# A change to a kernel

A Trainium2 kernel in Tile. Each change is traced through the code before it is run; then its result is given, and at the end why.

## The inputs

From the reference program:

~~~python
D_MODEL = 2048
BATCH = 1
SEQ = 512
DEPTH = 1
D_MIX = D_MODEL
D_CONV = D_MIX // 2
CONV_WIDTH = 3
N_HEADS = 8
HEAD_DIM = 128
D_ATTN = N_HEADS * HEAD_DIM
N_KV_HEADS = 2
GQA_GROUP = N_HEADS // N_KV_HEADS
D_KV = N_KV_HEADS * HEAD_DIM
N_BRANCH = 3
CMP_LEN = 32
CMP_STRIDE = 16
CMP_HIDDEN = 256
SLC_LEN = 64
N_SLC = 16
WINDOW = 512
Q_BLOCK = 128
ROPE_THETA = 10000.0
D_FF = 4 * D_MODEL
EPS = 1e-6
FORCE_BONUS = 1e4
D_IN = 3 * D_CONV + D_ATTN + 2 * N_BRANCH * D_KV + N_BRANCH * N_HEADS
kernel_name = "hybrid_shortconv_nsa_adaln_block"
_drawn_inputs = setup_inputs
def setup_inputs(seed: int = 0) -> dict:
    key = jax.random.key(seed)
    ks = jax.random.split(key, 24)
    f32 = jnp.float32
    def nrm(k, shape, s):
        return jax.random.normal(k, shape, f32) * s
    L = DEPTH
    return {
        "x": nrm(ks[0], (BATCH, SEQ, D_MODEL), 1.0),
        "c": nrm(ks[1], (BATCH, D_MODEL), 1.0),
        "w_ada": nrm(ks[2], (L, D_MODEL, 6 * D_MODEL), 0.5 * D_MODEL ** -0.5),
        "b_ada": nrm(ks[3], (L, 6 * D_MODEL), 0.02),
        "norm1_g": 1.0 + nrm(ks[4], (L, D_MODEL), 0.02),
        "w_in": nrm(ks[5], (L, D_MODEL, D_IN), D_MODEL ** -0.5),
        "conv_w": nrm(ks[6], (L, CONV_WIDTH, D_CONV), CONV_WIDTH ** -0.5),
        "conv_b": nrm(ks[7], (L, D_CONV), 0.02),
        "cmp_pe_k": nrm(ks[8], (L, CMP_LEN, HEAD_DIM), 0.1),
        "cmp_pe_v": nrm(ks[9], (L, CMP_LEN, HEAD_DIM), 0.1),
        "cmp_w1_k": nrm(ks[10], (L, CMP_LEN * HEAD_DIM, CMP_HIDDEN), (CMP_LEN * HEAD_DIM) ** -0.5),
        "cmp_w2_k": nrm(ks[11], (L, CMP_HIDDEN, HEAD_DIM), CMP_HIDDEN ** -0.5),
        "cmp_w1_v": nrm(ks[12], (L, CMP_LEN * HEAD_DIM, CMP_HIDDEN), (CMP_LEN * HEAD_DIM) ** -0.5),
        "cmp_w2_v": nrm(ks[13], (L, CMP_HIDDEN, HEAD_DIM), CMP_HIDDEN ** -0.5),
        "gnorm_conv_g": 1.0 + nrm(ks[14], (L, D_CONV), 0.02),
        "gnorm_attn_g": 1.0 + nrm(ks[15], (L, D_ATTN), 0.02),
        "w_out": nrm(ks[16], (L, D_MIX, D_MODEL), D_MIX ** -0.5),
        "norm2_g": 1.0 + nrm(ks[17], (L, D_MODEL), 0.02),
        "w_ff1": nrm(ks[18], (L, D_MODEL, D_FF), D_MODEL ** -0.5),
        "w_ff2": nrm(ks[19], (L, D_FF, D_MODEL), D_FF ** -0.5),
        "normf_g": 1.0 + nrm(ks[20], (D_MODEL,), 0.02),
    }
def setup_inputs(seed=0):
    import zlib
    import numpy as np
    out = dict(_drawn_inputs(seed))
    spreads = {}
    factors = {'norm1_g': 7.133,
     'conv_b': 191.53,
     'cmp_pe_k': 8.0,
     'cmp_pe_v': 13.234,
     'gnorm_conv_g': 112.316,
     'gnorm_attn_g': 109.901,
     'norm2_g': 18.091,
     'normf_g': 24.011}
    for name, (base, spread) in spreads.items():
        noise = np.random.default_rng([zlib.crc32(name.encode()), seed]).standard_normal(out[name].shape)
        drawn = base * np.exp(spread * noise) if base else spread * noise
        out[name] = __import__('jax').numpy.asarray(drawn.astype(out[name].dtype))
    for name, factor in factors.items():
        out[name] = (out[name] * factor).astype(out[name].dtype)
    return out
~~~

## The kernel

This version passes the check below. Parts that the changes do not touch are left out, as marked.

~~~python
import math
from itertools import cycle
from contextlib import ExitStack
import concourse.bass as bass
import concourse.tile as tile
from concourse import mybir
from concourse._compat import with_exitstack
F32 = mybir.dt.float32
F32R = mybir.dt.float32r
BF16 = mybir.dt.bfloat16
AF = mybir.ActivationFunctionType
OP = mybir.AluOpType
AX = mybir.AxisListType
P = 128
T = 512
D = 2048
NK = D // P
# ... lines 18 to 20 left out
NQ = T // P
# ... lines 22 to 29 left out
SHIFT = 16
VEC_W = 336 + 88
CST_W = 1281 - 1152 + 80
NMAIN = 29
NSIDE = 7
# ... lines 35 to 41 stand in the diff
LATER = 1.3
BURST = 1.0
SPARE = 2.0
# ... lines 45 to 63 stand in the diff
            setattr(self, e, Order.Engine(self, e, getattr(tc.nc, e)))
    class Engine:
        def __init__(self, order, name, real):
            self.order, self.name, self.real = order, name, real
        def __getattr__(self, op):
# ... lines 69 to 72 left out
    def extent(ap):
# ... lines 74 to 80 left out
        size = 0
        while dims and dims[0][0] <= size + 1 and len(dims) > 0:
            s, n = dims.pop(0)
            size += (n - 1) * s
        runs = 1
        for _, n in dims:
            runs *= n
        if runs > 16:
            return ap.name, ((lo, lo + size + sum((n - 1) * s for s, n in dims)),)
# ... lines 90 to 92 left out
        return ap.name, tuple((x, x + size) for x in starts)
# ... lines 94 to 102 left out
        for _, c in list(ap.ap)[1:]:
            n *= c
        return n
    def price(self, eng, op, out, ins, kw):
        n = Order.width(out)
        if "dma" in op:
            return (0.42 if eng == "sync" else 0.55), 0.0
        if eng == "tensor":
            if op == "matmul" and ins[0].name.startswith("ones"):
                return n * 0.0017, 0.2
            if op == "matmul" and ins[0].dtype == F32:
                return max(self.wide[0], n * self.wide[1]) * out.shape[0] / P, 0.2
            return (0.109 if op == "transpose" else max(0.1, n * self.pace)), 0.2
        if eng == "scalar":
            aps = len(ins) - 1
            more = 0.1 if kw.get("accum_out") is not None else 0.0
# ... lines 119 to 121 left out
        if op == "tensor_reduce":
            rows = max(Order.width(x) for x in ins)
# ... lines 124 to 133 left out
    def record(self, eng, op, real, args, kw):
        is_ap = lambda x: hasattr(x, "dep_tracking_offset")
        aps = [(k, v) for k, v in list(enumerate(args)) + list(kw.items()) if is_ap(v)]
        outs = [v for k, v in aps if k in (0, "out", "accum_out")]
        ins = [v for k, v in aps if k not in (0, "out", "accum_out")]
        x = Order.Node()
        x.i, x.eng, x.call = len(self.nodes), eng, (lambda: real(*args, **kw))
        x.cost, x.lag = self.price(eng, op, outs[0], ins, kw)
        x.cost += self.extra
        x.size = outs[0].nbytes() if "dma" in op else 0
        if outs[0].name.startswith("g"):
            x.size *= 1.3
        x.loose, x.preds, x.succs, x.born = self.loose, set(), [], []
        x.lane, x.slack, x.due = self.lane, self.slack, self.due
        read = {ap.name for ap in ins}
        for ap in outs + ins:
# ... lines 150 to 152 left out
            if name not in self.seen:
# ... lines 154 to 157 left out
                elif ap.space != bass.MemoryType.DRAM and name not in read and name not in self.outer:
# ... lines 159 to 161 left out
                    else:
                        ring = self.rings.setdefault(tag, [])
# ... lines 164 to 180 left out
        x.preds.update(self.seen[ap.name][0] for ap in outs + ins
                       if self.seen.get(ap.name) and ap.space != bass.MemoryType.DRAM)
        x.preds.discard(x.i)
        self.nodes.append(x)
    def keep(self, tile):
        self.kept.add(tile.name)
    def emit(self):
        nodes = self.nodes
        t, ideal, fixed, best = 0.0, {}, None, None
        for x in nodes:
# ... lines 191 to 193 left out
            for i in x.preds:
                nodes[i].succs.append(x.i)
        for n in range(self.passes):
# ... lines 197 to 199 left out
            ideal = {x.i: x.begin for x in nodes if x.eng == "tensor" and not x.loose}
            if n % 4 == 3:
                end = total
                for i in sorted(ideal, key=lambda i: -ideal[i]):
                    end -= nodes[i].cost
                    ideal[i] = min(ideal[i], end)
            t = total
            fixed = sorted(ideal, key=lambda i: (ideal[i], i)) if n % 2 == 0 else None
        self.total = best[0], sum(x.cost for x in nodes if x.eng == "tensor"), t
        for begin, i in best[1]:
            nodes[i].begin = begin
        prev = None
        for _, i in sorted(best[1]):
            ins = self.tc.keep_in_program_order(nodes[i].call())
            if nodes[i].born:
                if prev is not None:
                    self.tc.add_manual_dep(
                        ins.ins, prev.ins.name,
                        mybir.DependencyInfo(mybir.DependencyClass.NoSync, mybir.DependencyReason.DATA),
                        reason="slot order")
                prev = ins
    def plan(self, ideal, t, fixed):
        nodes = self.nodes
# ... lines 223 to 227 left out
        mine = sorted((n for x in nodes for n in x.born), key=lambda n: int(n.rsplit("_", 1)[1]))
        rank = {n: k for k, n in enumerate(mine)}
        for x in reversed(nodes):
            move = x.cost + x.lag if not x.size else 2.5 + x.size / Order.RATE
            x.late = min([nodes[s].late - (move if nodes[s].eng != x.eng or x.eng not in ("tensor", "vector") else x.cost)
                          for s in x.succs] + [ideal.get(x.i, t + 10.0 - x.due)])
        free = dict.fromkeys(("tensor", "vector", "scalar", "sync", "gpsimd"), 0.0)
        wire = 0.0
        ready = {e: [] for e in free}
        lanes = {}
        for i in fixed or [x.i for x in nodes if x.eng == "tensor" and not x.loose]:
            lanes.setdefault(0 if fixed else nodes[i].lane, []).append(i)
        for lane in lanes.values():
            lane.reverse()
        slots = sorted([0.0] * (self.count - len(self.outer)))
# ... lines 243 to 245 left out
        for x in nodes:
            x.left, x.ready = len(x.preds), 0.0
# ... lines 248 to 250 left out
        while len(out) < len(nodes):
            best = None
            for e in free:
                c = [(x, 0, None) for x in ready[e]]
                if e == "tensor":
                    c = [(x, -1, None) for x in ready[e]]
                    c += [(nodes[q[-1]], k, q) for k, q in lanes.items() if q and not nodes[q[-1]].left]
                for x, k, q in c:
                    at = max(free[e], x.ready + x.slack, wire - 2.0 if x.size else 0.0)
# ... lines 260 to 264 left out
                    key = (at, k, x.late, x.i)
# ... lines 266 to 270 left out
                q.pop()
            else:
                ready[e].remove(x)
            x.begin = at
            free[e] = at + x.cost
# ... lines 276 to 283 stand in the diff
                    if len(given) < len(mine):
                        given.append(max([end] + given[-1:]))
            for s in x.succs:
                y = nodes[s]
                y.left -= 1
                y.ready = max(y.ready, free[e] if e == y.eng and e in ("tensor", "vector") else end)
# ... lines 290 to 294 left out
def hybrid_layer(ctx: ExitStack, tc: tile.TileContext, a, out):
    nc = tc.nc
    PSUM = bass.MemoryType.PSUM
    consts = ctx.enter_context(tc.tile_pool(name="consts", bufs=1))
    small = ctx.enter_context(tc.tile_pool(name="small", bufs=4))
    mainp = ctx.enter_context(tc.tile_pool(name="mainp", bufs=NMAIN))
    dram = ctx.enter_context(tc.tile_pool(name="dram", bufs=1, space=bass.MemoryType.DRAM))
    front = ExitStack()
    attc = front.enter_context(tc.tile_pool(name="attc", bufs=1))
    stage = front.enter_context(tc.tile_pool(name="stage", bufs=2))
    def slot(dtype=F32, name="m"):
        return mainp.tile([P, SLOT], dtype, name=name, tag="m")
    def pair(dtype=F32, name="m"):
        return slot(dtype, name)[:, :2 * T].rearrange("p (a b) -> p a b", a=2)
# ... lines 309 to 313 left out
    vec = consts.tile([P, VEC_W], F32, name="vec")[:, :V_END]
# ... lines 315 to 318 left out
    def filler(engine, by=None):
        by = ones[:, None, :].to_broadcast([P, NQ, P]) if by is None else by
        cols = fill if len(by.shape) == 3 else fill[:, :by.shape[-1]]
        return engine.matmul(cols, ones, by, start=True, stop=True)
    tc.keep_in_program_order(nc.vector.memset(ones, 1.0))
    tc.keep_in_program_order(nc.vector.memset(eps, EPS))
    tc.keep_in_program_order(nc.scalar.activation(junk, eps, AF.Tanh))
# ... lines 326 to 332 stand in the diff
    accums = cycle([small.tile([P, T], F32, name="sacc", tag="acc2k", bufs=2) for _ in range(2)])
    kslc = [attc.tile([P, 2, 32 + T], F32R, name=f"kslc{g}") for g in range(NG)]
    vcmp = attc.tile([P, NG, 2, P], F32R, name="vcmp")
    causal = attc.tile([P, T], F32, name="causal")
# ... lines 337 to 347 left out
    class lane:
        def __init__(self, n):
            self.n = n
# ... lines 351 to 359 left out
    class floating:
        def __enter__(self):
            order.loose = True
        def __exit__(self, *_):
            order.loose = False
    def weights(src, cols=1024, spare=False, fast=False, stand=0.0):
        raw = next(wraw)[:, :cols]
        order.slack = stand
        nc.sync.dma_start(out=raw, in_=src)
        order.slack = 0.0
        wh, wl = (slot(F32R, name="sw") for _ in range(2)) if spare else next(whl)
# ... lines 371 to 373 left out
        else:
            nc.scalar.activation(wh, raw, AF.Copy)
        nc.vector.tensor_tensor(out=wl, in0=raw, in1=wh.bitcast(F32), op=OP.subtract)
        return wh, wl
    def split(dst, src):
        nc.scalar.activation(dst[:, 0], src, AF.Copy)
# ... lines 380 to 384 left out
    ident = vec[:, V_ID:V_END]
    nc.sync.dma_start(out=vec, in_=a["vec"][:, :V_END])
    ring = [slot(name="wa")[:, :1024] for _ in range(NWA)]
    lead_w = ring[:2]
    for i in range(2):
        nc.sync.dma_start(out=lead_w[i], in_=a["w_ada"][2 * M_SC1 * NK + i])
    cst = attc.tile([P, CST_W], F32, name="cst")[:, :C_END - C_CMASK]
    cmask = cst[:, :C_ROW - C_CMASK].rearrange("p (b n) -> p b n", b=NQ)
    rowv = cst[:, C_ROW - C_CMASK:]
    rot = pair(name="rot")
    cos, sin = rot[:, 0], rot[:, 1]
# ... lines 396 to 401 stand in the diff
    sc = small.tile([P, NK], F32, name="sc", bufs=1)
    nc.vector.tensor_tensor(out=sc, in0=half, in1=vec[:, V_C:V_ID], op=OP.mult)
    nc.scalar.activation(junk, half[:, 0:1], AF.Sqrt)
    first_b = small.tile([P, NK], F32, name="bg", bufs=1)
    nc.vector.scalar_tensor_tensor(out=first_b, in0=vec[:, V_BADA + M_SC1 * NK:V_BADA + M_SC1 * NK + NK], scalar=1.0,
                                   in1=vec[:, V_N1:V_N1 + NK], op0=OP.add, op1=OP.mult)
    part_done = set()
    turn = [2]
# ... lines 410 to 426 stand in the diff
                return
            c = slice(which * NK, which * NK + NK)
            v = late[:, LATE[which]]
            nc.vector.tensor_tensor(out=mod[:, c], in0=v[:, 0], in1=v[:, 1], op=OP.add)
            nc.vector.tensor_tensor(out=mod[:, c], in0=mod[:, c], in1=vec[:, V_BADA + c.start:V_BADA + c.stop],
                                    op=OP.add)
            return
        b = vec[:, V_BADA + n:V_BADA + n + 1]
        if which == M_SC1:
            nc.scalar.activation(acc[0], acc[0], AF.Identity, bias=acc[1])
            nc.scalar.activation(aff[:, k:k + 1], acc[0], AF.Identity, scale=vec[:, V_N1 + k:V_N1 + k + 1],
                                 bias=first_b[:, k:k + 1])
        else:
            nc.scalar.activation(acc[0], acc[0], AF.Identity, bias=acc[1])
            nc.scalar.activation(mod[:, n:n + 1], acc[0], AF.Identity, bias=b)
    def ada_steps(n):
        acc = halves_of(n)
        for i in range(2):
            w = ring[turn[0] % (4 if 0 in part_done else NWA)]
            turn[0] += 1
            order.slack = SLACK if n // NK not in (M_SC1, M_SH1) else 0.0
            nc.sync.dma_start(out=w, in_=a["w_ada"][2 * n + i])
            order.slack = 0.0
            dot(w, i, acc)
            order.slack = 0.0
            if i:
                bias_in(n, acc)
            yield 1.25
    def col(which, k):
        return mod[:, which * NK + k:which * NK + k + 1]
    def row_norm(bank, square, width, dst, t0=0, t1=NQ, slack=0.0, spread=0.0, table=None):
        total = bank()
        order.slack = slack
        for t in range(t0, t1):
            nc.tensor.matmul(total[:, t:t + 1], square[:, t * P:(t + 1) * P], ones[:, 0:1],
                             start=True, stop=True)
            order.slack = 0.0
        return row_bcast(bank, total[:, t0:t1], width, dst[:, t0 * P:t1 * P], spread, table)
    def row_bcast(bank, total, width, dst, spread=0.0, table=None):
        n = total.shape[-1]
        rs = small.tile([P, NQ], F32, name="rs")[:, :n]
        order.extra = TABLE if table is not None else 0.0
        nc.scalar.activation(rs, total, AF.Sqrt, scale=1.0 / width, bias=eps)
        if table is not None:
            nc.scalar.activation(junk, eps, table)
            order.nodes[-1].preds.add(order.nodes[-2].i)
        order.extra = 0.0
        nc.vector.reciprocal(rs, rs)
        ps = bank()
        order.slack = spread
        for t in range(n):
            nc.tensor.matmul(ps[:, t * P:(t + 1) * P], rs[:, t:t + 1].to_broadcast([P, P]), ident,
                             start=True, stop=True)
            order.slack = 0.0
        if dst is not None:
            nc.scalar.activation(dst, ps[:, :n * P], AF.Copy)
        return ps
    def modulate(x, k, which, sh):
        t = temp(name="tmod")[:, :x.shape[-1]]
        nc.scalar.activation(t, x, AF.Identity, scale=aff[:, which * NK + k:which * NK + k + 1],
                                 bias=col(sh, k))
        return t
    def scale_col(which, k, sc, g, n=1):
        nc.vector.scalar_tensor_tensor(out=aff[:, which * NK + k:which * NK + k + n],
                                       in0=mod[:, sc * NK + k:sc * NK + k + n], scalar=1.0,
                                       in1=vec[:, g + k:g + k + n], op0=OP.add, op1=OP.mult)
    side = proj.enter_context(tc.tile_pool(name="side", bufs=NSIDE, reuse_waits="tile"))
    spreads = [bank() for _ in range(4)]
    lead = bank()
    def across(dst, cols, slack=0.0):
        order.slack = slack
        for t in range(cols.shape[-1]):
            nc.tensor.matmul(dst[:, t * P:(t + 1) * P], cols[:, t:t + 1].to_broadcast([P, P]), ident,
                             start=t == 0, stop=True, skip_group_check=True)
            order.slack = 0.0
    for i in range(2):
        across(spreads[i], sc[:, NQ * i:NQ * i + NQ])
    for c in range(NK):
        o = c % 4 * 32
        nc.tensor.matmul(lead[o:o + 32, :P], sc[:, c:c + 1].to_broadcast([P, 32]),
                         lead_w[c // 8][:, c % 8 * P:c % 8 * P + P], start=c < 4, stop=c >= NK - 4)
    row = temp(name="row")[:, :P]
    nc.scalar.activation(row, lead[:, :P], AF.Copy, scale=1.0 / 32)
    across(spreads[2], sc[:, 2 * NQ:3 * NQ])
    nc.tensor.matmul(lead[:, P:P + 1], row, ones[:, 0:1], start=True, stop=True)
# ... lines 512 to 518 stand in the diff
            nc.scalar.activation(cs[i // 2][:, i % 2], spreads[i], AF.Copy)
# ... lines 520 to 526 stand in the diff
    def raw_tokens(k):
        if k % 2 == 0:
            nc.sync.dma_start(out=xs[k // 2], in_=a["xt"][k // 2])
# ... lines 530 to 535 stand in the diff
            nc.scalar.activation(u[:, 0], t, AF.Copy)
        nc.vector.tensor_tensor(out=u[:, 1], in0=t, in1=u[:, 0].bitcast(F32), op=OP.subtract)
        us.append(len(order.nodes) - 1)
    def squares(i):
        if 2 * i >= NU:
# ... lines 541 to 548 stand in the diff
            nc.vector.tensor_tensor(out=norm[0], in0=norm[0], in1=sq, op=OP.add)
    def root(st):
        sq = norm[0]
        nc.vector.tensor_tensor(out=sq[:, 0], in0=sq[:, 0], in1=sq[:, 1], op=OP.add)
        with floating():
            order.slack = ROOM
            for t in range(NQ):
                nc.tensor.matmul(st[:, t:t + 1], sq[:, 0, t * P:(t + 1) * P], ones[:, 0:1], start=t == 0, stop=True,
                                 skip_group_check=True)
                order.slack = 0.0
            rs = small.tile([P, NQ], F32, name="rs")
            nc.scalar.activation(rs, st[:, :NQ], AF.Sqrt, scale=1.0 / D, bias=eps)
            nc.vector.reciprocal(rs, rs)
            across(st, rs, ROOM)
        nc.scalar.activation(rb, st, AF.Copy)
    def tokens(k):
        x = xs[k // 2][:, k % 2]
        order.slack = STAND if k > NU + 1 else 0.0
        nc.vector.tensor_tensor(out=x, in0=x, in1=rb, op=OP.mult)
        order.slack = 0.0
        h = sides[k % NSIDE] if NU <= k < NU + NSIDE else pair(F32R, name="h_m")
        t = modulate(x, k, 0, M_SH1)
        nc.scalar.activation(h[:, 0], t, AF.Copy)
        return k, h, t
    def low(k, h, t):
        nc.vector.tensor_tensor(out=h[:, 1], in0=t, in1=h[:, 0].bitcast(F32), op=OP.subtract)
        hs[k] = h
    wb = small.tile([P, 16], F32, name="wb", bufs=1)
    def shifted():
        while spare[0] is None:
# ... lines 579 to 597 stand in the diff
    def rope(dst, ps):
        t = pair(name="rt")
        nc.vector.tensor_tensor(out=t[:, 0], in0=ps, in1=cos, op=OP.mult)
        yield 0.65
        nc.vector.tensor_tensor(out=t[0:64, 1], in0=ps[64:128], in1=sin[64:128], op=OP.mult)
        yield 0.65
        nc.vector.tensor_tensor(out=t[64:128, 1], in0=ps[0:64], in1=sin[0:64], op=OP.mult)
        yield 0.65
        nc.vector.tensor_tensor(out=dst, in0=t[:, 0], in1=t[:, 1], op=OP.add)
        yield 0.65
    def rope_split(dst, ps, scale):
        t = temp(name="rs2")
        yield from rope(t, ps)
        nc.scalar.activation(dst[:, 0], t, AF.Copy, scale=scale)
        yield 0.0
        nc.vector.scalar_tensor_tensor(out=dst[:, 1], in0=t, scalar=scale, in1=dst[:, 0].bitcast(F32),
                                           op0=OP.mult, op1=OP.subtract)
        yield 0.65
    kc, kwin = [], []
    def keys():
        kk = pair(name="kc")
        kc.extend(kk[:, g] for g in range(NG))
        for g in range(NG):
            yield from rope(kc[g], part[0, g])
        for g in range(NG):
# ... lines 623 to 625 left out
            for a_, b_ in zip(*pairs):
                yield a_ + b_
    def work():
        late = None
        for k in range(NU, NK):
            for w in (M_SC1, M_SH1):
                for n, cost in enumerate(ada_steps(w * NK + k)):
                    yield cost
                    if late is not None and n == 0:
                        low(*late)
                        late = None
                        yield 0.7
            late = tokens(k)
            yield 0.9
        low(*late)
        yield 0.7
        for k in range(NU):
            yield from ada_steps(M_SH1 * NK + k)
        yield from shifted()
        for k in range(NU):
            low(*tokens(k))
            yield 1.3
# ... lines 648 to 654 stand in the diff
    steps.append(("w_conv", 0))
    def blob(s):
        name, k = steps[s]
        return weights(a[name][k], cols=NCV * P if name == "w_cv" else 1024, fast=s == 0)
    raw_tokens(0)
    w = blob(0)
    for _ in ada_steps(M_SC1 * NK + 1):
        pass
    plain = list(range(NK // 2))
    flow = work()
    clock, ready = 0.0, 0.0
    for s, (name, k) in enumerate(steps[:-1]):
# ... lines 667 to 669 left out
        if (grp, k) in begins:
            ps = [bank() for _ in range(width)]
            for n in range(width) if k else ():
                if k == NU:
                    nc.vector.tensor_tensor(out=ps[n], in0=part[grp, n], in1=rb, op=OP.mult)
                elif n % 2:
                    nc.vector.tensor_copy(ps[n], part[grp, n])
                else:
                    nc.scalar.activation(ps[n], part[grp, n], AF.Copy)
            spare[0] = bank() if grp else None
        wh, wl = w
        h = sides[k] if k < NU else hs[k]
# ... lines 682 to 686 left out
        for n in range(width) if s not in BY_PART else ():
            c = slice(n * P, (n + 1) * P)
            mm3(ps[n], wh[:, c], wl[:, c], h[:, 0], h[:, 1], first, k == NK - 1, True)
        ready += 0.7 * width
        if s < NU - 1:
            raw_tokens(s + 1)
            w = blob(s + 1)
            if s + 2 < NU:
                for _ in ada_steps(M_SC1 * NK + s + 2):
                    pass
        else:
            w = blob(s + 1)
            clock += 1.2
            nxt = steps[s + 1][1]
            if s == 2 * NU - 2:
                while plain:
                    squares(plain.pop(0))
# ... lines 704 to 710 stand in the diff
                if (grp, n) not in part:
                    if n % 2 == 0:
                        pp = pair(name="part")
                    part[grp, n] = pp[:, n % 2]
                nc.scalar.activation(part[grp, n], ps[n], AF.Copy)
        while s >= 2 * NU and clock < ready - 1.0:
# ... lines 717 to 722 left out
    while hs[NU - 1] is None:
        next(flow)
    for grp in range(2):
        biased(grp)
    for cost in keys():
        pass
# ... lines 729 to 734 stand in the diff
        return next(others)
    def more_ada(n):
        for _ in range(min(n, len(todo))):
            m = todo.pop(0)
            acc = halves_of(m)
            for i in range(2):
                w = ring[turn[0] % 4]
                turn[0] += 1
                order.slack = SLACK
                nc.sync.dma_start(out=w, in_=a["w_ada"][2 * m + i])
                order.slack = 0.0
# ... lines 746 to 757 left out
    def project(src, tiles):
        ps = bank()
        for half in range(2):
            wh, wl = ahead.pop() if ahead else weights(src(half))
            for j in range(8):
                k = half * 8 + j
                s = slice(j * P, (j + 1) * P)
# ... lines 765 to 769 left out
    nc.sync.dma_start(out=cw2, in_=a["vec"][:, V_END:])
    def compress(srcs):
        parts = []
        for which, src in enumerate(srcs):
            pe = cw2[:, which * 32:which * 32 + 32]
            for hf in range(2):
                t = slot(name="ct")
# ... lines 777 to 786 left out
                yield
        def load(blk):
            both = []
            for which in range(2):
                w = slot(name="sw")[:, :1024]
                nc.sync.dma_start(out=w, in_=a["cmp_w1"][which * 8 + blk])
                both.append((w, len(order.nodes) - 1))
            return both
        ahead = [load(blk) for blk in range(2)]
        yield
        pc = other()
        for blks in ((0,), (1,), (2,), (3,), (4, 5), (6, 7)):
            needs = [i for n in range(len(blks)) for _, i in ahead[n]]
            for blk in blks:
                both = ahead.pop(0)
                for j in range(4):
                    l = blk * 4 + j
                    m = slice((l % 16) * 64, (l % 16) * 64 + 64)
                    for which in range(2):
                        order.slack = BURST if (blk, j, which) == (blks[0], 0, 0) else 0.0
                        nc.tensor.matmul(pc[which * 64:which * 64 + 64, :256], parts[2 * which + l // 16][:, m],
                                         both[which][0][:, j * 256:(j + 1) * 256], start=l == 0, stop=l == 31)
                        if (blk, j, which) == (blks[0], 0, 0):
                            order.nodes[-1].preds.update(needs)
            order.slack = 0.0
            while len(ahead) < 4 and blks[-1] + 1 + len(ahead) < 8 and (blks[0] > 1 or len(ahead) < 2):
                ahead.append(load(blks[-1] + 1 + len(ahead)))
            yield
        hid, tt = temp([P, 256], name="hid"), temp([P, 256], name="htt")
        nc.scalar.activation(hid, pc[:, :256], AF.Copy)
        nc.vector.tensor_tensor(out=tt, in0=hid, in1=hid, op=OP.mult)
        nc.vector.tensor_scalar(tt, tt, 0.044715, 1.0, op0=OP.mult, op1=OP.add)
        nc.vector.tensor_tensor(out=tt, in0=tt, in1=hid, op=OP.mult)
        nc.scalar.activation(tt, tt, AF.Tanh, scale=math.sqrt(2.0 / math.pi))
        nc.vector.tensor_scalar(tt, tt, 1.0, 0.5, op0=OP.add, op1=OP.mult)
        nc.vector.tensor_tensor(out=hid, in0=hid, in1=tt, op=OP.mult)
# ... lines 823 to 826 left out
        nc.scalar.activation(hidt.rearrange("p i n -> p (i n)"), pt[:, :2 * P], AF.Copy)
        yield
# ... lines 829 to 989 left out
    def attention(g, qb):
# ... lines 991 to 997 left out
        for b in (1, 2):
# ... lines 999 to 1003 left out
            for r in range(NR):
# ... lines 1005 to 1011 left out
                nc.vector.tensor_tensor_reduce(out=p[:, :L], in0=s[:, o:w], in1=causal[:, T - L:], scale=-1.0,
                                               scalar=BIG, op0=OP.add, op1=OP.min,
                                               accum_out=nm[:, r:r + 1])
                nc.scalar.activation(p[:, :L], p[:, :L], AF.Exp, bias=nm[:, r:r + 1], scale=-1.0,
                                     accum_out=sm[:, r:r + 1])
# ... lines 1017 to 1077 left out
        st = next(turned)
# ... lines 1079 to 1084 left out
    def attention_norm(q0, q1):
# ... lines 1086 to 1089 left out
        for y in yp:
            nc.vector.tensor_tensor(out=y[:, :, c], in0=y[:, :, c],
                                    in1=ra[:, None, c].to_broadcast([P, 2, c.stop - c.start]), op=OP.mult)
    ya, yp = [], []
    m = 2
    for g in range(NG):
# ... lines 1096 to 1100 left out
        for qb in range(NQ):
# ... lines 1102 to 1124 left out
    nc = order = Order(tc, x1[0].tensor.tag, NMAIN, pace=0.000444)
    order.wide = (0.235, 0.00205)
# ... lines 1127 to 1132 left out
    class Low:
        def __init__(self, t, at, moved):
            self.t, self.at, self.moved = t, at, moved
# ... lines 1136 to 1139 left out
        def parts(self):
            return [slice(0, 7 * P), slice(7 * P, 8 * P)] if self.moved else [slice(0, 8 * P)]
# ... lines 1142 to 1150 left out
    LO, HI = slice(0, HT), slice(HT, T)
    halves = (LO, HI)
    whole = slice(0, T)
# ... lines 1154 to 1162 left out
    def hilo(dst, src, minus=False):
        high, low = dst
        nc.scalar.activation(high, src, AF.Copy, scale=-1.0 if minus else 1.0)
        for c in low.parts() if isinstance(low, Low) else [slice(0, 1024)]:
            x, h = src[:, c], high[:, c].bitcast(F32)
            if minus:
                nc.vector.scalar_tensor_tensor(out=low[:, c], in0=x, scalar=-1.0, in1=h,
                                               op0=OP.mult, op1=OP.subtract)
# ... lines 1171 to 1179 left out
            nc.vector.tensor_tensor(out=sacc[:, c], in0=sacc[:, c], in1=sq, op=OP.add)
    def residual(ps, m, c):
        xm = x1[m // 2][:, m % 2, c]
        nc.vector.scalar_tensor_tensor(out=xm, in0=ps, scalar=col(M_G1, m), in1=xm,
                                       op0=OP.mult, op1=OP.add)
# ... lines 1185 to 1190 stand in the diff
        for i in range(8):
            s = slice(i * P, (i + 1) * P)
            mm3(pm[i], wh[:, s], wl[:, s], mixa[k][:, 0], mixa[k][:, 1], k == 0, k == 7)
    for i in range(8):
        residual(pm[i][:, whole], i, whole)
# ... lines 1196 to 1199 left out
    for i in range(8):
# ... lines 1201 to 1207 left out
        else:
            dst = [slot(F32R, name="kw")[:, :1024] for _ in range(2)]
        kept.append(hilo(dst, raw_blob(a["w_oa2"][i])))
    def late_out(hf):
        ps = [bankf() for _ in range(4)]
        for i in range(8):
            wh, wl = kept[i]
            for k in range(8):
                s = slice(k * P, (k + 1) * P)
# ... lines 1217 to 1227 left out
    def tslot():
        return slot(F32R, name="tk")[:, :4 * HT].rearrange("p (k h t) -> p k h t", k=2, h=2)
    def tsplit(dst, src):
        nc.scalar.activation(dst[:, :, 0], src, AF.Copy)
# ... lines 1232 to 1234 left out
    def normed(kp, hf):
# ... lines 1236 to 1238 left out
        nc.vector.tensor_tensor(out=t, in0=x[:, :, c], in1=r2[:, None, c].to_broadcast([P, 2, HT]),
                                op=OP.mult)
        for u in range(2):
            k = 2 * kp + u
            nc.scalar.activation(x[:, u, c], t[:, u], AF.Identity, scale=aff[:, NK + k:NK + k + 1],
                                 bias=col(M_SH2, k))
    def half_norm(hf, dst):
        with floating():
# ... lines 1247 to 1274 left out
    def operands(raw, n, minus=False):
        def tile(i):
            return hl_tile(n < 6 or n % 7 == i)
# ... lines 1278 to 1281 left out
        yield hilo(tile(0), a11)
        yield hilo(tile(1), s2)
# ... lines 1284 to 1296 left out
    CHAIN = {B1: ("a", True, False), U6: ("b", True, False), T5: ("c", True, False),
# ... lines 1298 to 1423 left out
        nc.scalar.activation(xm, xm, AF.Copy, scale=vec[:, V_NF + m:V_NF + m + 1])
# ... lines 1425 to 1429 left out
    def scale_high(k0, k1, after=None):
# ... lines 1431 to 1440 left out
        def add(n):
            for t in range(2):
                nc.tensor.matmul(total[:, t:t + 1], parts[n][:, t * P:(t + 1) * P], ones[:, 0:1], start=n == t == 0,
                                 stop=n == len(parts) - 1, skip_group_check=True)
# ... lines 1445 to 1481 left out
    def plain(q):
# ... lines 1483 to 1510 left out
    for f in range(8):
# ... lines 1512 to 1518 left out
        for q in range(3 if last else 4):
            raw = [raw_blob(a["w_f2"][4 * f + q, b]) for b in range(4)]
            ps = [{}, {}]
            for i, w in enumerate(operands(raw, 4 * f + q)):
                if f == 0 and q < 3 and i == B2:
                    residual_pairs()
                ch, first, end = CHAIN[i]
                for j in range(2):
# ... lines 1527 to 1532 left out
                    if i == B1:
                        if f == 0:
                            nc.scalar.activation(base[mp], b, AF.Copy)
# ... lines 1536 to 1559 left out
    plain(3)
    order.emit()
    ffn.close()
def _shape_constants(np):
# ... lines 1564 to 1574 left out
    for b in range(NQ):
# ... lines 1576 to 1579 left out
def _layouts(np, x, c, w_ada, b_ada, norm1_g, w_in, conv_w, conv_b, cmp_pe_k, cmp_pe_v, cmp_w1_k,
             cmp_w2_k, cmp_w1_v, cmp_w2_v, gnorm_conv_g, gnorm_attn_g, w_out, norm2_g, w_ff1, w_ff2,
             normf_g):
    def tiles(w):
        k, n = w.shape
        h = k // 1024
        return w.reshape(h, 8, P, n // P, P).transpose(3, 0, 2, 1, 4).reshape(h * n // P, P, 1024)
    def cols(v):
        return v.reshape(-1, P).T
    def quads(w):
        w = w.reshape(-1, 2, 2, P, 1024)
# ... lines 1591 to 1593 left out
    d["xt"] = x[0].T.reshape(NK // 2, 2, P, T).transpose(0, 2, 1, 3)
    d["w_ada"] = w_ada[0].T.reshape(96, P, 2, 1024).transpose(0, 2, 1, 3).reshape(192, P, 1024)
    d["w_ada"][32:34] = w_ada[0][:, NK * P:NK * P + P].reshape(2, 8, P, P).transpose(0, 2, 1, 3).reshape(2, P, 1024)
    d["vec"] = np.concatenate(
        [cols(b_ada), cols(norm1_g), cols(conv_w), cols(conv_b), cols(gnorm_conv_g), cols(gnorm_attn_g),
         cols(norm2_g), cols(normf_g), c[0].reshape(NK, P).T, np.eye(P, dtype=np.float32), cmp_pe_k[0].T, cmp_pe_v[0].T, cmp_w2_k[0][:P], cmp_w2_k[0][P:],
         cmp_w2_v[0][:P], cmp_w2_v[0][P:]], axis=1)
    d["w_kv"] = np.concatenate([w_in[:, 4096:4864], w_in[:, 5120:5376]], axis=1).reshape(NK, P, 1024)
    conv = w_in[:, :3072].reshape(D, 3, 8, P)[:, [1, 2, 0]].transpose(0, 2, 1, 3).reshape(D, 3072)
# ... lines 1603 to 1609 stand in the diff
                          np.zeros((D, 4), np.float32)], axis=1)
          .reshape(4, 4, P, 272).transpose(0, 2, 1, 3).reshape(4, P, BLOB) for g in range(NG)]
    d["w_v"] = np.concatenate(wv)
    d["cmp_w1"] = np.concatenate([w[0].reshape(8, 4, P, 256).transpose(0, 2, 1, 3).reshape(8, P, 1024)
                                  for w in (cmp_w1_k, cmp_w1_v)])
    d["w_oc"] = tiles(w_out[0][:1024])
    d["w_oa"] = w_out[0][1024:, :1024].reshape(8, P, 1024)
    d["w_oa2"] = tiles(w_out[0][1024:, 1024:])
    d["w_f1"] = quads(w_ff1[0].reshape(8, 2, P, 32, 2, P).transpose(3, 4, 1, 2, 0, 5))
    d["w_f2"] = quads(w_ff2[0].reshape(8, 4, 2, P, 4, 2, 2, P).transpose(0, 4, 6, 2, 3, 5, 1, 7))
    return d
OUT_SHAPE = (2, D * T // 2)
def unpack(out):
    import numpy as np
    low = out[0].reshape(2, 2, P, 2, T).transpose(1, 2, 0, 3, 4).reshape(T // 2, D)
    high = out[1].reshape(NK // 2, P, 2, T // 2).transpose(3, 0, 2, 1).reshape(T // 2, D)
    return np.concatenate([low, high]).reshape(1, T, D)
# ... lines 1627 to 1640 left out
~~~

## The check

Each version is built for the chip and then run in the instruction-level simulator with its race detector on. The run must end, and the outputs must be finite and agree with the reference within bounds. A version can fail by a data race, a semaphore race, a deadlock, NaN or inf, wrong values, a read of memory that it has not written, or a refusal by the build. The simulator fills memory that was never written with NaN and refuses most reads of bytes that still belong to an earlier tile. Tile gives a tile its slot at its first write; tiles of one tag take their slots in the order in which the code first writes them, while other ready work may be reordered; a deadlock over slots is found when the kernel is built.

## Change 1, to the kernel above

~~~diff
--- before.py
+++ after.py
@@ -35,7 +35,7 @@
 NWA = 8
 NBANK = 6
 NCV = 7
-NU = 4
+NU = 6
 SLACK = 1.0
 SOON = 10.0
 STAND = 10.0
@@ -45,19 +45,21 @@
 TABLE = 1.28
 ROOM = 1.0
 EARLIER = 30.0
+NGATE = 10
+KEEP = 0.0
 V_BADA, V_N1, V_CW, V_CB, V_GC, V_GA, V_N2, V_NF, V_C, V_ID, V_END = \
     0, 96, 112, 136, 144, 152, 160, 176, 192, 208, 336
 C_COS, C_SIN, C_MASK, C_CMASK, C_ROW, C_END = 0, 512, 1024, 1152, 1280, 1281
 M_SH1, M_SC1, M_G1, M_SH2, M_SC2, M_G2 = range(6)
 class Order:
-    RATE, RUSH = 340e3, 410e3
+    RATE, RUSH = 340e3, 365e3
     class Node:
         __slots__ = ("i", "eng", "call", "cost", "lag", "size", "preds", "succs", "late", "loose", "born",
                      "begin", "ready", "left", "lane", "slack", "due")
-    def __init__(self, tc, tag, count, passes=1, pace=0.000456, rush=0.0):
+    def __init__(self, tc, tag, count, passes=1, pace=0.000456, rush=0.0, rate=RATE):
         self.tc, self.tag, self.count, self.passes = tc, tag, count, passes
         self.lane, self.kept, self.slack, self.wide, self.pace = 0, set(), 0.0, (0.11, 0.00182), pace
-        self.rush = rush
+        self.rush, self.rate = rush, rate
         self.nodes, self.past, self.seen, self.rings = [], {}, {}, {}
         self.outer, self.loose, self.due, self.extra = set(), False, 0.0, 0.0
         for e in ("tensor", "vector", "scalar", "sync", "gpsimd"):
@@ -276,8 +278,8 @@
             end = at + x.cost + x.lag
             if x.size:
                 wire = max(wire, at + 1.5)
-                wire += x.size / (Order.RUSH if wire < self.rush else Order.RATE)
-                end = wire + (2.8 if wire < self.rush else 2.3 if e == "gpsimd" else 0.7)
+                wire += x.size / (Order.RUSH if wire < self.rush else self.rate)
+                end = wire + (2.2 if wire < self.rush else 2.3 if e == "gpsimd" else 0.7)
             for n in ends.get(x.i, ()):
                 users[n] -= 1
                 if not users[n] and (n in rank or n in self.outer) and n not in self.kept:
@@ -326,7 +328,7 @@
     for _ in range(2):
         tc.keep_in_program_order(filler(nc.tensor))
     xs = [pair(name="x2") for _ in range(NK // 2)]
-    nc = order = Order(tc, xs[0].tensor.tag, NMAIN, passes=16, pace=0.000444, rush=40.0)
+    nc = order = Order(tc, xs[0].tensor.tag, NMAIN, passes=16, pace=0.000444, rush=40.0, rate=325e3)
     order.wide = (0.225, 0.00178)
     ts = [small.tile([P, T], F32, name="t", tag="t", bufs=5) for _ in range(5)]
     scr, temps = ts[0].bitcast(BF16), cycle(ts[1:])
@@ -396,6 +398,7 @@
     mod = consts.tile([P, 96], F32, name="mod")
     aff = consts.tile([P, 2 * NK], F32, name="aff")
     cs = [pair(name="cs") for _ in range(2)]
+    csd = [dram.tile([P, 2, T], F32, name=f"csd{i}") for i in range(2)]
     half = small.tile([P, 72], F32, name="half", bufs=1)[:, :NK]
     nc.scalar.activation(half, vec[:, V_C:V_ID], AF.Tanh, scale=0.5)
     nc.vector.tensor_scalar(half, half, 1.0, 0.5, op0=OP.add, op1=OP.mult)
@@ -410,17 +413,21 @@
     def dot(w, i, acc):
         nc.vector.scalar_tensor_tensor(out=scr, in0=w, scalar=1.0, in1=cs[i].rearrange("p a b -> p (a b)"),
                                        op0=OP.mult, op1=OP.mult, accum_out=acc[i])
-    late = attc.tile([P, 4, 2, NK], F32, name="late")
-    LATE = {M_G1: 0, M_SC2: 1, M_SH2: 2, M_G2: 3}
+    late = attc.tile([P, 3, 2, NK], F32, name="late")
+    LATE = {M_G1: 0, M_SC2: 1, M_SH2: 2}
     counted = dict.fromkeys(LATE, 0)
     def halves_of(n):
         which, k = divmod(n, NK)
+        if which == M_G2:
+            return [mod[:, m:m + 1] for m in (n, M_SC1 * NK + k)]
         if which not in LATE:
             acc = next(accs)
             return [acc[:, i:i + 1] for i in range(2)]
         return [late[:, LATE[which], i, k:k + 1] for i in range(2)]
     def bias_in(n, acc):
         which, k = divmod(n, NK)
+        if which == M_G2:
+            return
         if which in LATE:
             counted[which] += 1
             if counted[which] < NK:
@@ -512,7 +519,7 @@
     nc.scalar.activation(aff[:, 0:1], lead[:, P:P + 1], AF.Identity, scale=vec[:, V_N1:V_N1 + 1],
                          bias=first_b[:, 0:1])
     across(spreads[3], sc[:, 3 * NQ:])
-    for i in range(NQ):
+    for i in range(NQ - 1):
         if i % 2 == 0:
             nc.vector.tensor_copy(cs[i // 2][:, i % 2], spreads[i])
         else:
@@ -520,7 +527,7 @@
     hs, us = [None] * NK, []
     part = {}
     todo = [M_G1 * NK + k for k in range(NK)] + [w * NK + k for k in range(NK) for w in (M_SC2, M_SH2)] \
-        + [M_G2 * NK + k for k in range(NK)]
+        + [M_G2 * NK + k for k in range(NK - NGATE)]
     rb = accum("rb")
     sides = [side.tile([P, 2, T], F32R, name="h") for _ in range(NSIDE)]
     norm, spare = [None], [None]
@@ -530,6 +537,9 @@
         x, u = xs[k // 2][:, k % 2], sides[k]
         if k < 2:
             nc.scalar.activation(u[:, 0], x, AF.Copy, scale=aff[:, k:k + 1])
+        if k == 0:
+            nc.scalar.activation(cs[1][:, 1], spreads[3], AF.Copy)
+            order.nodes[-1].preds.add(len(order.nodes) - 2)
         t = temp(name="tmod")
         nc.scalar.activation(t, x, AF.Copy, scale=aff[:, k:k + 1])
         if k > 1:
@@ -541,8 +551,7 @@
             nc.sync.dma_start(out=xs[i], in_=a["xt"][i])
         sq = pair(name="sq2")
         nc.scalar.activation(sq, xs[i], AF.Square)
-        if i < 2:
-            order.nodes[-1].preds.add(us[i + 1])
+        order.nodes[-1].preds.add(us[min(i + 4, len(us) - 1)])
         if norm[0] is None:
             norm[0] = sq
         else:
@@ -579,19 +588,21 @@
             yield 0.1
         st = spare[0]
         br = pair(name="br").rearrange("p a b -> p (a b)")[:, :NU * P]
-        with floating():
-            across(st, mod[:, M_SH1 * NK:M_SH1 * NK + NU], SPARE)
-        nc.scalar.activation(br, st[:, :NU * P], AF.Copy)
+        for k in range(0, NU, NQ):
+            n = min(NQ, NU - k)
+            with floating():
+                across(st, mod[:, M_SH1 * NK + k:M_SH1 * NK + k + n], SPARE)
+            nc.scalar.activation(br[:, k * P:(k + n) * P], st[:, :n * P], AF.Copy)
         for n in range(8 + NCV):
-            if n % 2 == 0:
-                w = ring[turn[0] % NWA]
-                turn[0] += 1
-                order.slack = SLACK
-                nc.sync.dma_start(out=w[:, :2 * NU * P], in_=a["w_t"][n // 2])
-                order.slack = 0.0
-            nc.vector.scalar_tensor_tensor(out=scr[:, :NU * P], in0=w[:, n % 2 * NU * P:(n % 2 + 1) * NU * P], scalar=1.0,
+            w = ring[turn[0] % NWA][:, :NU * P]
+            turn[0] += 1
+            order.slack = SLACK
+            nc.sync.dma_start(out=w, in_=a["w_t"][n])
+            order.slack = 0.0
+            nc.vector.scalar_tensor_tensor(out=scr[:, :NU * P], in0=w, scalar=1.0,
                                            in1=br, op0=OP.mult, op1=OP.mult, accum_out=wb[:, n:n + 1])
-            yield 0.6
+            yield 0.15 * NU
+        turn[0] += turn[0] % 2
     def biased(grp):
         for n in range((8, NCV)[grp]):
             nc.scalar.activation(part[grp, n], part[grp, n], AF.Identity, bias=wb[:, 8 * grp + n:8 * grp + n + 1])
@@ -648,7 +659,7 @@
         while todo:
             yield from ada_steps(todo.pop(0))
     BY_PART = (0, 1, 2, 3)
-    stretches = [(0, 0, NU), (1, 0, NU), (0, NU, 7), (1, NU, 10), (0, 7, NK), (1, 10, NK)]
+    stretches = [(0, 0, NU), (1, 0, NU), (0, NU, 8), (1, NU, 10), (0, 8, NK), (1, 10, NK)]
     steps = [(("w_kv", "w_cv")[grp], k) for grp, k0, k1 in stretches for k in range(k0, k1)]
     begins = {(grp, k0) for grp, k0, _ in stretches}
     finals = {(grp, k1 - 1) for grp, _, k1 in stretches}
@@ -704,7 +715,7 @@
                 root(spare[0])
             while s + 1 >= 2 * NU and hs[nxt] is None and steps[s + 1][0] != "w_conv":
                 clock += next(flow)
-        if s > 1 and plain:
+        if s > 4 and plain:
             squares(plain.pop(0))
         if last:
             for n in range(width):
@@ -729,6 +740,10 @@
     part_done.add(0)
     while turn[0] % 2:
         next(flow)
+    for i in range(2):
+        order.slack = KEEP
+        nc.gpsimd.dma_start(out=csd[i], in_=cs[i])
+        order.slack = 0.0
     both = [next(banks) for _ in range(8)]
     banks, others = cycle(both[:NBANK]), cycle(both[NBANK:])
     def other():
@@ -1185,6 +1200,25 @@
         square_into(sacc, xm, c, m == 0)
     x1d = [dram.tile([P, 2, T], F32, name=f"x1d{i}") for i in range(NK // 2)]
     sacc = accum()
+    def gates_left():
+        again = [slot(name="cs")[:, :1024] for _ in range(2)]
+        for i in range(2):
+            nc.sync.dma_start(out=again[i], in_=csd[i].rearrange("p a b -> p (a b)"))
+        wide = [slot(name="wa")[:, :1024] for _ in range(4)]
+        for k in range(NK - NGATE, NK):
+            n = M_G2 * NK + k
+            for i in range(2):
+                w = wide[2 * (k % 2) + i]
+                order.slack = SLACK
+                nc.sync.dma_start(out=w, in_=a["w_ada"][2 * n + i])
+                order.slack = 0.0
+                nc.vector.scalar_tensor_tensor(out=w, in0=w, scalar=1.0, in1=again[i], op0=OP.mult, op1=OP.mult,
+                                               accum_out=halves_of(n)[i])
+        c = slice(M_G2 * NK, M_G2 * NK + NK)
+        v = mod[:, M_SC1 * NK:M_SC1 * NK + NK]
+        nc.vector.tensor_tensor(out=mod[:, c], in0=mod[:, c], in1=v, op=OP.add)
+        nc.vector.tensor_tensor(out=mod[:, c], in0=mod[:, c], in1=vec[:, V_BADA + c.start:V_BADA + c.stop], op=OP.add)
+    gates_left()
     pm = [bankf() for _ in range(8)]
     for k in range(8):
         wh, wl = oa[k] if k < 2 else hilo(hl_tile(), raw_blob(a["w_oa"][k]))
@@ -1603,7 +1637,7 @@
     d["w_cv"] = conv[:, :NCV * P].reshape(NK, P, NCV * P)
     d["w_conv"] = tiles(conv[:, NCV * P:])
     lead = np.concatenate([d["w_kv"][:NU], d["w_cv"][:NU], np.zeros((NU, P, (16 - 8 - NCV) * P), np.float32)], axis=2)
-    d["w_t"] = lead.reshape(NU, P, 8, 2, P).transpose(2, 4, 3, 0, 1).reshape(8, P, 2 * NU * P)
+    d["w_t"] = lead.reshape(NU, P, 16, P).transpose(2, 3, 0, 1).reshape(16, P, NU * P)
     d["w_q"] = w_in[:, 3072:4096].reshape(8, 2, P, 2, 512).transpose(3, 0, 2, 1, 4).reshape(16, P, 1024)
     wv = [np.concatenate([w_in[:, 4864 + P * g:4864 + P * g + P], w_in[:, 5376 + P * g:5376 + P * g + P],
                           w_in[:, 5632 + 12 * g:5632 + 12 * g + 12],
~~~

### Trace

1. Hunks in diff order.
 - Constants: `NU` 4 to 6, new `NGATE` 10 and `KEEP` 0.0. `RUSH`, `rate` and the 2.2 latency change only the planner's time model.
 - `Order(..., rate=325e3)`: planner only.
 - `csd`: two DRAM tiles [P, 2, 512].
 - `late` goes from 4 to 3 rows. M_G2 halves go to `mod` columns, and `bias_in` returns early for M_G2.
 - `range(NQ - 1)`: the copy of `spreads[3]` moves into `raw_tokens(0)`.
 - `todo` loses ten M_G2 entries.
 - `squares` gets a new pred index and starts at `s > 4`.
 - `shifted`: broadcast in two rounds on one bank, one DMA per `w_t[n]`, and a parity fix on `turn`.
 - `stretches`: 8 instead of 7 for group 0.
 - GpSimd DMAs store `cs` to `csd`.
 - `gates_left()` in the third planner takes 6 slots of tag m.
 - `w_t` layout becomes (16, P, NU*P).

2. Planner. `def __init__(..., rate=RATE)` is evaluated in the class body after `RATE, RUSH = ...`, so the default resolves. These numbers only choose issue order; dependencies remain. Closed.

3. `NU` = 6 and `sides`. `raw_tokens(k)` writes `sides[0..5]` of 7. `tokens(k)` for 6 <= k < 13 uses `sides[k % 7]`: k=6 gives 6, k=7 gives 0, k=12 gives 5. Is `sides[0]` overwritten before group 1 has read it? The flow is first advanced at s=11, when `s + 1 >= 2 * NU`, after the step-11 matmuls were recorded. Every read of `sides[0..5]` by both groups precedes the rewrite in program order, and Tile tracks that write after read. Main-slot `h` tiles: k=13..15 plus k=0..5 is 9; formerly 11..15 plus 0..3, also 9.

4. Start-up. `raw_tokens(s + 1)` runs for s=0..4 and the ada step for `s + 2 < NU` for s=0..3, so aff[2..5] is recorded before raw_tokens(2..5). `xs[0..2]` come from `raw_tokens` at even k; `squares` loads i when `2 * i >= NU`, so i=3..7. No gap.
 `squares` first runs at s=5, when `us` holds six entries: i=0 takes us[4], the rest us[5]. All are earlier nodes, so no cycle. Five run at s=5..9 and three at s=10 = 2*NU-2, then `root`, before the first use of `rb` at s=12.

5. The moved copy. Does anything read `cs[1][:, 1]` first? `dot(w, 1, acc)` does, first in `ada_steps(M_SC1 * NK + 1)`, which follows `raw_tokens(0)`. `preds.add(len(order.nodes) - 2)` names the preceding `u[:, 0]` activation, not the copy itself. Between `lead = bank()` and that call no printed line takes another bank, so `spreads[3]` still holds its broadcast. ScalarE reads PSUM legally.

6. `shifted`, data. `lead` is 1024+896+128 = 2048 columns = 16*128; the reshape gives w_t[n] as [output column, 768 input rows]. `br` is `[:, :768]` of a 1024-wide slot. Round k=0 fills 0..511 and k=4, n=2, fills 512..767 from `st[:, :256]`. The second round's rewrite of `st` follows the ScalarE read through Tile's tracking. `scr` is 1024 bf16 wide and 768 are used. n reaches 14 < 16. `turn` enters even, gains 15, then 1: even again.

7. `shifted`, written bits. The second `across` starts with t==0, which clears the bits of the whole bank and then sets only columns 0..255. The Trainium skill's PSUM page says a matmul without first_mm overwrites where the bit is clear. Does this bank later become `ps[7]` of a seeded group-0 stretch?
 If `banks` cycles over 8, the spare of a group-1 stretch would be the eighth bank, which the next group 0 seeds with `tensor_copy` or ACT. So `shifted` must not run during stretch (1, 6..9), s=14..17.
 Costs before `shifted`: k=6 costs 5.9, nine more at 6.6 give 59.4, the last `low` 0.7, and six SH1 columns at 2.5 give 15: total 81.0.
 At s=17 `ready` = 33.6+29.4+11.2+19.6 = 93.8. `clock` has 13 additions of 1.2 = 15.6. The loop stops once clock reaches 92.8, with an overshoot of at most about 1.25, so the flow has spent at most about 78.5. That is below 81.0.
 At s=18 `spare[0]` is None and `shifted` yields 0.1 until s=26, the last group-1 stretch. Nothing seeded follows it. The hazard is real in form but not reached; the unseen lines 717 to 722 are taken to add the yielded costs.

8. `root`'s bank. Its `across(st, rs, ROOM)` covers four blocks, so all 512 columns have their bits set before that bank is seeded at s=12. Stretch boundaries 8 and 10 keep the `begins` and `finals` pairs matched, with (0,6) and (1,6) meeting `k == NU`.

9. M_G2 in `mod`. The halves go to mod[80+k] and mod[16+k]. Are columns 16..31 used? M_SC1 writes `aff` directly, never `mod`, so they were never filled and no printed read touches them. `todo` covers k=0..5 and `gates_left` covers 6..15, so all 16 columns of both ranges are written before the two adds, provided `todo` empties. It is 10 entries shorter than the list that already had to be drained for `counted` to reach NK. `late` has no remaining M_G2 index.

10. `csd`. `cs` is complete long before the GpSimd DMA, and later `todo` dots only read it. The read in `gates_left` comes after the first planner emitted; the later planner ignores this DRAM read, but Tile tracks its own DRAM tile, so sync waits for the GpSimd DMA's completion. Shapes: [P,2,512] to [P,2,512], then [P,1024] to [P,1024].

11. `gates_left`. Creation order is again0, again1, wide0..3; first writes come in that order (k=6 uses wide 0 and 1, k=7 uses 2 and 3). The indices 2n+i run from 172 to 191, within 192. The in-place `out=w, in0=w` has identical extents, all in SBUF, and `accum_out` goes to fp32 [P,1]. `mod` and `vec` are in `consts`, so they survive the closed front pools.
 Can six slots deadlock? These tiles depend only on DMAs and VectorE and are freed without any later tile. The count of live slots there rests on lines left out; the printed 8 `x1` tiles and about 8 `mixa` tiles would leave room.
 M_G2 is a gate for the FFN, whose use comes after the adds in program order.

12. Phase-1 slots. 8 `xs`, 8 ring, 2 `cs` and 1 `rot` make 19; 8 `part` and 2 `sq2` bring 29 of 29, the same peak as with NU=4. `root` releases `norm` without needing the last `part` tiles.

13. Weighing. No fault survives. The riskiest access is the half-width `across` in `shifted`, closed by `while spare[0] is None` together with the cost count of step 7. Next is slot room for `gates_left`, partly out of sight. The forecast is a pass.

Verdict before the run: it passes the check (chance of passing: 80 in 100).

### Result

The version passed the check. It also gave the right result on a Trainium2 chip.

## Why change 1 passed

A near version read memory that it had not written, or went out of bounds:

~~~text
RuntimeError: Attempt to read data for sbuf tensor mod_130 (id: 48) accessed memory that's uninitialized
~~~

From that version to this one:

~~~diff
--- before.py
+++ after.py
@@ -603,4 +603,5 @@
                                            in1=br, op0=OP.mult, op1=OP.mult, accum_out=wb[:, n:n + 1])
             yield 0.15 * NU
+        turn[0] += turn[0] % 2
     def biased(grp):
         for n in range((8, NCV)[grp]):
~~~

It could most easily have broken at the ring counter. `shifted` now issues one `w_t` DMA per n, 15 in all (8 + NCV), each with `turn[0] += 1`; every `ada_steps` column adds two. Later `while turn[0] % 2:` with `next(flow)` serves to finish a column caught between its halves: an even count means none is open.

The near version lacks `turn[0] += turn[0] % 2`. The count, even on entry, leaves `shifted` odd, so the test is inverted. It stops only after a column's first half. That column has already left the list through `todo.pop(0)`, its generator is left suspended, and `more_ada` takes only what remains in `todo`. Its second half and its `bias_in` never run. For a column in `LATE`, `counted[which]` stays below NK, so the group's adds into `mod` are never made. The message, a read of uninitialized `mod_130`, fits this. It names no column; M_G1 is likely, since `todo` begins with it. With the line, 15 + 1 = 16 keeps the parity and every column completes.

The rule comes from the code; the message confirms the missing write. That nothing resumes `flow` later rests partly on left-out lines.

The trace in hindsight. The forecast was right. Step 6 recounted the parity correctly ("gains 15, then 1: even again") but never tied it to `while turn[0] % 2:`, so the decisive reason is missing. Step 9 left the completion of each column conditional, "provided `todo` empties"; emptying alone is not enough, because an entry popped into a suspended generator is lost. Step 13 ranked the half-written bank of step 7 first; its counts recompute: 81.0, 93.8, 15.6 and about 78.5. One detail of step 4 is false, without harm: `rb` is first read at s=11, not s=12, because the flow that step 3 has advancing at s=11 reaches `tokens(6)`, which multiplies by `rb`; `root` at s=10 still comes before it. Steps 7, 11 and 12 rested on left-out lines (cost summing, bank cycling, live slots); the passing build and run settle those doubts for this kernel, and the right result on the chip agrees.

To carry over. When a change alters how often a shared counter advances, find every test of that counter's parity or remainder, and check that it still marks the boundary at which a suspended generator may be abandoned.
